# A change to a kernel

A Trainium2 kernel in raw Bass. Each change is traced through the code before it is run; then its result is given, and at the end why.

## The inputs

From the reference program:

~~~python
D_MODEL = 1024
BATCH = 1
SEQ = 256
DEPTH = 4
DEC_BATCH = 8
DEC_SEQ = 8
PAST_LEN = 2048
PAGE_SIZE = 128
N_MIXERS = 4
EPS = 1e-6
CHUNK = 128
D_A = D_MODEL
A_GROUPS = 8
A_GDIM = D_A // A_GROUPS
POOL_WINDOWS = (2, 4, 8, 16)
POOL_GROUPS = len(POOL_WINDOWS)
POOL_GDIM = D_MODEL // POOL_GROUPS
POOL_BUF = max(POOL_WINDOWS) - 1
D_C = D_MODEL
CONV_WIDTH = 31
CONV_BUF = CONV_WIDTH - 1
GDN_HEADS = 8
GDN_DK = 128
GDN_DV = 128
GDN_CONV = 4
GDN_BUF = GDN_CONV - 1
GDN_QKV = GDN_HEADS * (2 * GDN_DK + GDN_DV)
GDN_CHUNK = 64
D_FF = 2816
FFN_CONV = 3
FFN_BUF = FFN_CONV - 1
N_A = (DEPTH + 3) // 4
N_B = (DEPTH + 2) // 4
N_C = (DEPTH + 1) // 4
N_D = DEPTH // 4
kernel_name = 'hybrid_chunkmlp_pool_conformer_gdn_step'
F32 = jnp.float32
~~~

The reference program's inputs, by name, type and shape:

~~~text
x_prompt: float32 [1, 256, 1024]
x_sample: float32 [8, 8, 1024]
state_pool: float32 [1, 8, 15, 1024]
state_conv: float32 [1, 8, 30, 1024]
state_gdn_conv: float32 [1, 8, 3, 3072]
state_gdn_S: float32 [1, 8, 8, 128, 128]
state_ffn_conv: float32 [4, 8, 2, 2816]
norm_mix_g: float32 [4, 1024]
norm_ffn_g: float32 [4, 1024]
norm_final_g: float32 [1024]
a_w_in: float32 [1, 1024, 2048]
a_b_in: float32 [1, 2048]
a_ln_g: float32 [1, 1024]
a_ln_b: float32 [1, 1024]
a_w_s: float32 [1, 8, 128, 128]
a_b_s: float32 [1, 8, 128]
a_w_out: float32 [1, 1024, 1024]
b_w_grp: float32 [1, 4, 256, 256]
b_scale: float32 [1, 1024]
c_w_pw1: float32 [1, 1024, 2048]
c_b_pw1: float32 [1, 2048]
c_w_dw: float32 [1, 31, 1024]
c_b_dw: float32 [1, 1024]
c_ln_g: float32 [1, 1024]
c_ln_b: float32 [1, 1024]
c_w_pw2: float32 [1, 1024, 1024]
c_b_pw2: float32 [1, 1024]
d_w_qkv: float32 [1, 1024, 3072]
d_w_conv: float32 [1, 4, 3072]
d_w_ab: float32 [1, 1024, 16]
d_dt_bias: float32 [1, 8]
d_a_log: float32 [1, 8]
d_w_g: float32 [1, 1024, 1024]
d_o_norm_g: float32 [1, 128]
d_w_out: float32 [1, 1024, 1024]
f_w_up: float32 [4, 1024, 5632]
f_w_dw: float32 [4, 3, 2816]
f_b_dw: float32 [4, 2816]
f_w_down: float32 [4, 2816, 1024]
~~~

## The kernel

This version passes the check below. Parts that the changes do not touch are left out, as marked.

~~~python
from contextlib import ExitStack
import concourse.bass as bass
from concourse import mybir
F32 = mybir.dt.float32
F32R = mybir.dt.float32r
ACT = mybir.ActivationFunctionType
ALU = mybir.AluOpType
P = 128
D = 1024
KT = D // P
SEQ, NB, DEC = 256, 8, 8
NT = SEQ + NB * DEC
DEPTH = 4
DFF = 2816
FT = DFF // P
PARTS = ((0, 6), (6, 11), (11, 17), (17, 22))
EPS = 1e-6
SLOTS = 4
# ... lines 19 to 22 left out
DVETAPS = tuple(CONVW - p - a for p, a in zip(PETAPS, ACTTAPS))
POOLW = (2, 4, 8, 16)
XPARTS = ((0, 2), (2, 5), (5, 8))
CHUNK = 64
CHUNKS = SEQ // CHUNK
# ... lines 28 to 33 stand in the diff
def _columns():
    at, out = 0, {}
# ... lines 36 to 50 left out
START, _u = {}, 0
for _n, _l, _c, _w in PHASES:
    START[_n, _l] = _u
# ... lines 54 to 69 left out
class Steps:
    def __init__(self, eng, sem):
        self.eng, self.sem, self.n, self.off = eng, sem, 0, 0
    def mark(self, ins):
        ins.then_inc(self.sem, 1)
        self.n += 1
    def wait(self, but=0):
        self.eng.wait_ge(self.sem, self.off + (self.n - but))
    def enter(self, b, first, per):
        self.at, self.per = self.n, per
# ... lines 80 to 86 left out
def trunk_kernel(nc, t, out, layers=DEPTH):
    ctx = ExitStack()
    with ctx:
        def sb(name, shape, dt=F32):
            return ctx.enter_context(nc.sbuf_tensor(name, shape, dt))
        def sem(name):
            return ctx.enter_context(nc.semaphore(name))
        bank = [ctx.enter_context(nc.psum_tensor(f"bank{i}", [P, 512], F32)) for i in range(8)]
        acc = bank[:4]
        stat = bank[4]
        mixb = bank[5:8]
        raw = [sb(f"raw{i}", [P, UNIT]) for i in range(SLOTS)]
# ... lines 99 to 110 left out
        GT = nc.alloc_sbuf_tensor_at("GT", [P, KT * NT], F32, offset=nc.sbuf_base - 4 * FT * NT)
# ... lines 112 to 115 left out
        R = sb("R", [P, NT])
# ... lines 117 to 132 left out
        raw_full = [sem(f"raw_full{i}") for i in range(SLOTS)]
        hi_ready, lo_ready, unit_done = sem("hi_ready"), sem("lo_ready"), sem("unit_done")
        half_ready = sem("half_ready")
        evac = sem("psum_evacuated")
# ... lines 137 to 166 left out
        conv_taps, vf_ready, gated = sem("conv_taps"), sem("vf_ready"), sem("gated")
# ... lines 168 to 170 left out
        qk_ready, qk_hist, qk_tail = sem("qk_ready"), sem("qk_history"), sem("qk_tail")
        ab_v, ab_a, ab_t = sem("ab_vector"), sem("ab_scalar"), sem("ab_tensor")
# ... lines 173 to 181 left out
        sv_done, vs_ready, vs_turned, vns_ready = sem("sv_done"), sem("vs_ready"), sem("vs_turned"), sem("vns_ready")
        vx_ready, sdec_ready, sx_done, ss_ready = sem("vx_ready"), sem("sdec_ready"), sem("sx_done"), sem("ss_ready")
# ... lines 184 to 189 stand in the diff
        y_ready, y_stored, fout, stored = sem("y_ready"), sem("y_stored"), sem("fout"), sem("stored")
        def col(name, i=0):
            at = COL[name] + i if isinstance(i, int) else i + COL[name]
            return par[:, at:at + 1] if isinstance(at, int) else par[:, bass.ds(at, 1)]
        def tile_of(buf, m, width=NT):
            return buf[:, m * width:(m + 1) * width] if isinstance(m, int) else buf[:, bass.ds(m * width, width)]
        def prompt(ap):
            return ap[:, 0:SEQ]
# ... lines 198 to 213 left out
        at = 2 * KT * NT
# ... lines 215 to 223 left out
        at = KT * (2 * NB + 1) * 15
# ... lines 225 to 257 left out
        SS = two(NB * P)
# ... lines 259 to 273 left out
        dec, QT, eg = fsil, [a[:, 0:NT] for a in ftap], tmb
# ... lines 275 to 280 left out
        AB, XG, G1, RW, RN = kh[0], kh[1], LT[0], LT[1], TT[0]
        gT, KD = TT[1], kw[0]
# ... lines 283 to 286 left out
        scr_g = nc.dram_tensor("scr_g", [HEADS, 2, NT], F32).ap()
        scr_n = nc.dram_tensor("scr_n", [2 * HEADS, NT], F32).ap()
        GDN_STORED = 18 + 1 + 2 * HEADS
        ZEROS = 9 + len(zeroed) + len(VNs)
        BETA, GC, KDEC, EG = 0, 32, 64, 96
        C_BETA, C_GC, C_KDEC, C_EG, C_BEG = (HEADS * i for i in range(5))
        def tile3(ap):
            return ap.rearrange("p (n t) -> p n t", n=3)
        def bcast(ap, n, w):
# ... lines 296 to 302 stand in the diff
        NORMS = 2 * layers
# ... lines 304 to 306 left out
        def _(sp):
# ... lines 308 to 310 left out
            def load(name, l, b, k):
# ... lines 312 to 316 left out
                if name == "b_grp":
                    sp.dma_start(raw[k][:, 0:4 * P].rearrange("p (u n) -> p u n", u=2),
                                 arr[2 * k:2 * k + 2].rearrange("u p n -> p u n")).then_inc(raw_full[k], 16)
                    return
                if name == "f_down":
                    a, z = PARTS[k][0] * P, PARTS[k][1] * P
                    src = arr[b, :, a:z] if isinstance(b, int) else \
                        arr[bass.ds(b, 1), :, a:z].rearrange("a p n -> (a p) n")
                else:
                    z, a = arr.shape[-1], 0
                    src = arr[b * 4 + k, :, :] if isinstance(b, int) else \
                        arr[bass.ds(b * 4 + k, 1), :, :].rearrange("a p n -> (a p) n")
                sp.dma_start(raw[k][:, 0:z - a], src).then_inc(raw_full[k], 16)
            def load_vg(j):
# ... lines 331 to 337 stand in the diff
                    sp.wait_ge(lo_ready, START["d_vg", 3] + 10)
                    src = t["d_vg"][4 * b + 3, :, :]
                else:
                    sp.wait_ge(late_lo, b)
                    sp.wait_ge(par_in, 16)
                    src = t["d_vg"][bass.ds(b * 4 + 3, 1), :, :].rearrange("a p n -> (a p) n")
# ... lines 344 to 349 stand in the diff
                sp.dma_start(scr_n, RN[0:2 * HEADS, 0:NT]).then_inc(rows_stored, 16)
            def gdn_state_stores(b):
                for x in range(2):
# ... lines 353 to 355 left out
                    for name, buf in (("gdn_Sp", Sst[x]), ("gdn_Ss", SS[x])):
                        dst = out[name][h] if isinstance(h, int) else \
                            out[name][bass.ds(h, 1), :, :].rearrange("a p n -> (a p) n")
                        sp.dma_start(dst, buf).then_inc(stored, 16)
            def gdn_row_loads(b):
                for x in range(2):
                    h = b * 2 + x
                    if isinstance(b, int):
                        if x == 0:
                            sp.wait_ge(rows_stored, 48)
                            sp.wait_ge(lo_ready, START["d_vg", 3] + 12)
# ... lines 367 to 377 left out
                    sp.dma_start(raw[2 + x][:, 0:2 * NT], srcs[0].partition_broadcast(P)).then_inc(rows_in[x], 16)
                    sp.dma_start(gcb[x], srcs[1].partition_broadcast(P)).then_inc(rows_in[x], 16)
                    sp.dma_start(beb[x], srcs[2].partition_broadcast(P)).then_inc(rows_in[x], 16)
            def gdn_state_loads(b):
                for x in range(2):
# ... lines 383 to 389 left out
                    sp.dma_start(SS[x], src).then_inc(states_in[x], 16)
            for name, l, n, w in phases:
# ... lines 392 to 413 left out
                if name == "d_ab":
# ... lines 415 to 417 left out
                    sp.wait_ge(unit_done, START["d_ab", 3])
# ... lines 419 to 425 left out
                if name == "d_vg":
# ... lines 427 to 434 stand in the diff
                        load_gate(b)
# ... lines 436 to 439 left out
                if name == "d_out":
                    sp.wait_ge(late_lo, 4)
                    load(name, l, 0, 1)
                    sp.wait_ge(kq_ready, HEADS)
                    sp.wait_ge(eg_ready, HEADS)
                    sp.wait_ge(diff_ready, HEADS)
                    sp.wait_ge(diffi_ready, HEADS)
# ... lines 447 to 449 left out
                    sp.wait_ge(qk_tail, 24)
# ... lines 451 to 456 left out
                if name == "f_up" and l == 2:
# ... lines 458 to 461 left out
                    for m in range(KT):
                        z = tile_of(zpad, m, CW)
                        sp.dma_start(out["conv_p"][m], z[:, SEQ:SEQ + 30]).then_inc(stored, 16)
                        sp.dma_start(out["conv_s"][m], in_pad(z, 30, DEC, 30)).then_inc(stored, 16)
# ... lines 466 to 471 left out
                if name == "f_up":
                    if l == 0:
                        sp.wait_ge(unit_done, START["f_up", 0] + 1)
# ... lines 475 to 497 left out
        def _(pool):
# ... lines 499 to 506 left out
            def split_lo(u, k, w):
                pool.wait_ge(hi_ready, u + 1)
                if not isinstance(u, int) or u >= SLOTS:
                    pool.wait_ge(unit_done, u - (SLOTS - 1))
                half = w // P // 2 * P
                pool.tensor_tensor(wlo[k][:, 0:half], raw[k][:, 0:half], whi[k][:, 0:half].bitcast(F32),
                                   ALU.subtract).then_inc(half_ready, 1)
                pool.tensor_tensor(wlo[k][:, half:w], raw[k][:, half:w], whi[k][:, half:w].bitcast(F32),
                                   ALU.subtract).then_inc(lo_ready, 1)
# ... lines 516 to 551 left out
            def head_lo(h):
                for x in range(2):
                    pool.wait_ge(h_hi, h + (htile(3, False) + x + 1))
                    pool.tensor_tensor(tile_of(Hl, h + x), hbuf[x][:, :], tile_of(Hh, h + x).bitcast(F32),
                                       ALU.subtract).then_inc(h_ready, 1)
# ... lines 557 to 562 left out
            def gate_low(b):
                pool.wait_ge(late_hi, b + 1)
                pool.tensor_tensor(wlo[1][:, :], raw[1][:, :], whi[1][:, :].bitcast(F32), ALU.subtract).then_inc(late_lo, 1)
            def gdn_pair(b, last=False):
                for x in range(2):
# ... lines 568 to 570 left out
                    pool.tensor_tensor(WQ[x][:, 0:NT], qh[x][:, 0:NT], eg[x][:, :], ALU.mult).then_inc(qe_ready, 1)
                if isinstance(b, int) and b == 0:
                    pool.wait_ge(masks_ready, 2)
                for lev in range(5):
                    n = 3 if lev < 2 else 2
                    for x in range(2):
                        if lev == 0:
                            pool.wait_ge(l_ready, b * 2 + (x + 1))
                            pool.wait_ge(tt_ready, b * 2 + (x + 1))
                        pool.tensor_tensor(LV[x][lev].rearrange("p (n t) -> p n t", n=n),
# ... lines 581 to 588 stand in the diff
                        h = b * 2 + x
                        pool.wait_ge(nd_ready, h + 1)
                        pool.tensor_tensor(dec[x][:, 0:NT], mstrict[:, 0:NT], ndif[x], ALU.subtract).then_inc(diff_ready, 1)
                        pool.wait_ge(qt_ready, h + 1)
                        pool.tensor_tensor(deci[x], mincl[:, 0:NT], ndif[x], ALU.subtract).then_inc(diffi_ready, 1)
                    gate_low(b + 1)
# ... lines 595 to 602 stand in the diff
                    if isinstance(b, int) and h == 0:
                        pool.wait_ge(mseq_ready, 1)
                    pool.tensor_tensor(sampled(VX[x][:, 0:512], NB // 2), bcast(VNs[x], NB // 2, P),
                                       mseq[:, 0:NB // 2].rearrange("p (b t) -> p b t", t=1).to_broadcast([P, NB // 2, P]),
# ... lines 607 to 612 stand in the diff
                n, o = B[0:64, BANDN:BANDO], B[0:120, BANDO:BW]
                G.mark(pool.memset(B[:, 16:BW], 1.0 / w))
                G.mark(pool.tensor_copy(B[:, 0:16], par[:, COL["inv"] + 16 * g:COL["inv"] + 16 * g + 16]))
                G.wait()
                G.mark(pool.affine_select(out=x, in_=x, compare_op=ALU.is_ge, fill=0.0, base=0,
                                          pattern=[[1, P + 16]], channel_multiplier=-1))
                G.mark(pool.affine_select(out=y, in_=y, compare_op=ALU.is_ge, fill=0.0, base=0,
                                          pattern=[[1, P]], channel_multiplier=-1))
                n3, o3 = sampled(n), sampled(o)
# ... lines 622 to 625 left out
                G.wait()
# ... lines 627 to 632 left out
                pool.affine_select(out=o3, in_=o3, compare_op=ALU.is_ge, fill=0.0, base=14,
                                   pattern=[[15, NB], [0, DEC]], channel_multiplier=-1).then_inc(band_ready, 1)
                G.wait()
                G.mark(pool.affine_select(out=n3, in_=n3, compare_op=ALU.is_ge, fill=0.0, base=w - 1,
                                          pattern=[[-DEC, NB], [-1, DEC]], channel_multiplier=1))
                pool.tensor_tensor(x[:, 0:P], x[:, 0:P], ident[:, :], ALU.subtract).then_inc(band_ready, 1)
                pool.tensor_tensor(y, y, ident[:, :], ALU.subtract).then_inc(band_ready, 1)
                G.wait()
                pool.tensor_tensor(n, n, ident[0:64, 0:64], ALU.subtract).then_inc(band_ready, 1)
            def pool_copies(m):
                x, new = tile_of(Gf, m), pnew[:, m * 135:(m + 1) * 135]
                pool.wait_ge(g_hi, 2 * KT + m + 1)
                pool.tensor_copy(new[:, 0:15], x[:, SEQ - 15:SEQ]).then_inc(pool_copied, 1)
# ... lines 646 to 659 left out
            for name, l, n, w in phases:
                u0, first = START[name, l], 0
                if name == "a_in":
                    pool.wait_ge(half_ready, 2)
                    pool.wait_ge(lo_ready, 2)
                    for k in range(2, 8):
                        split_lo(k, k % 4, w)
                    first = 2
                    pool.wait_ge(mix_in, 48)
                    for ap, width in ((wsT, 128), (wbd, 64)):
                        v = ap.rearrange("p (g i) -> p g i", i=width)
                        pool.affine_select(out=v, in_=v, compare_op=ALU.is_ge, fill=0.0, base=0,
# ... lines 672 to 680 stand in the diff
                    pool.tensor_tensor(mseq[:, 0:NB // 2], mseq[:, 0:NB // 2], mseq[:, NB // 2:NB], ALU.add).then_inc(mseq_ready, 1)
                    scaled_keys(0)
                    gdn_pair(0)
                    with pool.Fori(1, 3) as b:
# ... lines 685 to 750 left out
        def _(pe):
# ... lines 752 to 942 left out
            if layers > 2:
                u0 = START["c_pw1", 2]
                def glu_units(m):
                    for v in range(2):
# ... lines 947 to 949 left out
                        else:
                            pe.wait_ge(evac, u - 1)
# ... lines 952 to 993 left out
                for m in range(3, KT):
                    pe.wait_ge(evac, u0 + m - 2)
                    unit(u0 + m, m % 4, Hh, Hl, acc[m % 4][:, 0:NT], range(KT))
                ffn(2)
            if layers > 3:
                u0 = START["d_ab", 3]
                pe.wait_ge(evac, u0 - 4)
# ... lines 1001 to 1015 left out
                for k in range(4):
                    pe.wait_ge(evac, u0 - 4 if k < 3 else u0)
# ... lines 1018 to 1025 left out
                for k in range(12):
# ... lines 1027 to 1029 left out
                    if k == 4:
                        pe.wait_ge(consts, ZEROS)
                        pe.wait_ge(ab_v, G_READY)
                        turn(mixb[2], G1).then_inc(ab_t, 1)
                    if k == 5:
                        pe.wait_ge(ab_a, GT_READY)
                        for c in range(3):
# ... lines 1037 to 1047 stand in the diff
                pe.wait_ge(ab_a, COLS_READY)
# ... lines 1049 to 1055 stand in the diff
                    def T(ap, c, w=P):
                        return ap[:, c * P:c * P + w]
                    def gate(a, z):
                        if a == 0:
                            pe.wait_ge(late_hi, b + 1)
                            pe.wait_ge(late_lo, b + 1)
                        for i in range(a, z):
                            kt, part = i // 3, i % 3
                            w = (whi[1], whi[1], wlo[1])[part][:, kt * P:(kt + 1) * P]
                            ins = nc.tensor.matmul(bank[5][:, 0:NT], w, tile_of((Gh, Gl, Gh)[part], kt),
                                                   start=i == 0, stop=i == 3 * KT - 1)
                        if z == 3 * KT:
                            ins.then_inc(late_done, 1)
# ... lines 1069 to 1086 left out
                    for x in range(2):
                        h = b * 2 + x
# ... lines 1089 to 1099 stand in the diff
                        if lev == 0:
                            pe.wait_ge(t_ready, b * 2 + (x + 1))
# ... lines 1102 to 1124 left out
                            ins = nc.tensor.matmul(T(bank[4 * x + 2], c), T(Bm[x], c), T(TT[x], c), start=True, stop=True)
                        ins.then_inc(tb_done, 1)
# ... lines 1127 to 1133 stand in the diff
                                keys_by_queries(1, bank[6])
                            if lev < 4:
                                change(lev, x)
# ... lines 1137 to 1143 stand in the diff
                        pe.wait_ge(qt_ready, b * 2 + (x + 1))
                        for c in T3:
# ... lines 1146 to 1216 left out
                u0, h0 = START["d_out", 3], htile(3, False)
# ... lines 1218 to 1222 left out
                for m in range(4, KT):
                    pe.wait_ge(evac, u0 + m - 2)
# ... lines 1225 to 1243 left out
        def _(act):
# ... lines 1245 to 1453 left out
            if layers > 2:
                u0 = START["c_pw1", 2]
                for m in range(KT):
# ... lines 1457 to 1469 left out
                    nc.scalar.activation(rep[:, 0:32, :], overlapped(z), ACT.Copy).then_inc(rep_ready, 1)
# ... lines 1471 to 1485 left out
                nc.scalar.activation(sd[:, :], acc[3][:, 0:NT], ACT.Sqrt, scale=1.0 / D, bias=eps[:, 0:1]).then_inc(ln_std, 1)
# ... lines 1487 to 1496 left out
            if layers > 3:
# ... lines 1498 to 1504 left out
                def qk_history(n, st, i):
                    nc.scalar.activation(in_pad(fpad[i], 3, 0, 3), sampled(tile_of(fst, st, 24)),
                                         ACT.Copy).then_inc(qk_hist, 1)
                def qk_body(b, first=False, last=False):
                    for k in range(4):
                        n, i = b * 4 + k, k % 2
                        st = b * 6 + (k // 2 * 3 + k % 2)
# ... lines 1512 to 1523 left out
                        nc.scalar.activation(sample(tile_of(qk, n)), rest, ACT.Silu).then_inc(qk_ready, 1)
                        new = tile_of(fnew, st, 27).rearrange("p (b t) -> p b t", b=NB + 1)
                        nc.scalar.activation(new, tails(fpad[i], 3), ACT.Copy).then_inc(qk_tail, 1)
# ... lines 1527 to 1536 left out
                qk_body(3, last=True)
                u0 = START["d_vg", 3]
                def gate_high(b):
                    act.wait_ge(late_in, b * 16 + 16)
                    if isinstance(b, int) and b == 0:
                        act.wait_ge(unit_done, START["d_vg", 3] + 10)
                    else:
                        act.wait_ge(late_done, b)
# ... lines 1545 to 1555 stand in the diff
                        square(15, 1)
                    act.wait_ge(conv_taps, n + 1)
                    separate(h)
                    at = padded_at(3)
                    rest = ftq[x][:, at:at + NB * 11].rearrange("p (b t) -> p b t", b=NB)[:, :, 0:DEC]
                    nc.scalar.activation(prompt(tile_of(VT, h)), ftq[x][:, 0:SEQ], ACT.Silu)
# ... lines 1562 to 1606 stand in the diff
                        dst = dec[k % 2][:, 0:NT] if k < 2 else deci[k % 2]
                        nc.scalar.activation(dst, dst, ACT.Exp).then_inc(decay_ready, 1)
                def growth(b):
                    for x in range(2):
                        act.wait_ge(rows_in[x], b * 48 + 48)
                        nc.scalar.activation(eg[x][:, :], gcb[x], ACT.Exp).then_inc(eg_ready, 1)
                def values(b):
                    for x in range(2):
                        separate(b)
# ... lines 1616 to 1621 stand in the diff
                nc.scalar.activation(mlev[5], mixb[0][:, 0:P], ACT.Copy).then_inc(masks_ready, 1)
                decays(0)
                def gdn_pair(b, last=False):
# ... lines 1625 to 1635 left out
                    for x in range(2):
                        act.wait_ge(t_turned, b * 2 + (x + 1))
                        nc.scalar.activation(Tm[x], bank[4 * x][:, 0:TW], ACT.Copy).then_inc(t_ready, 1)
                        if x == 0:
                            values_scaled(0)
                    for lev in range(5):
                        w = (3 if lev < 2 else 2) * P
                        for x in range(2):
                            act.wait_ge(lt_done, b * 10 + (2 * lev + x + 1))
                            nc.scalar.activation(Bm[x][:, 0:w], bank[4 * x][:, 0:w], ACT.Copy).then_inc(b_ready, 1)
# ... lines 1646 to 1651 left out
                    def gated_late():
                        act.wait_ge(late_evac, b + 1)
                        separate(b)
                        nc.scalar.activation(tile_of(GT, b * 2 + 1), tile_of(GT, b * 2 + 1), ACT.Silu).then_inc(gated, 1)
# ... lines 1656 to 1681 left out
                    if not last:
                        act.wait_ge(s_ready, b * 8 + 8)
                        act.wait_ge(sdec_ready, b * 2 + 2)
# ... lines 1685 to 1701 left out
        def _(dve):
            S = Steps(dve, dve_steps)
            vec = nc.vector
            def hidden_lo(t_, kt, i):
                dve.wait_ge(h_hi, t_ + 1)
                vec.tensor_tensor(tile_of(Hl, kt), hbuf[i][:, :], tile_of(Hh, kt).bitcast(F32),
                                  ALU.subtract).then_inc(h_ready, 1)
# ... lines 1709 to 1946 left out
            if layers > 2:
# ... lines 1948 to 1969 left out
                def taps(m, first, end):
                    last = DVETAPS[m] - 1
                    if first == 0:
                        dve.wait_ge(rep_ready, m + 1)
                    for k in range(first, end):
# ... lines 1975 to 1980 left out
                        else:
                            ins = vec.scalar_tensor_tensor(out=o if k < last else blocks(tile_of(Z3, m)), in0=src,
                                                           scalar=w, in1=o, op0=ALU.mult, op1=ALU.add)
                        S.mark(ins)
                    if first <= last < end:
                        z = tile_of(Z3, m)
                        S.wait()
                        S.mark(vec.tensor_tensor(z, z, taken[1 - last % 2][:, 0:NT], ALU.add))
                def combine(m):
                    dve.wait_ge(conv_done, m + 1)
                    S.wait()
                    z = tile_of(Z3, m)
                    ins = vec.tensor_tensor(z, z, mixb[m % 2][:, 0:NT], ALU.add)
                    if m == KT - 1:
                        S.mark(ins)
                        S.wait()
                        dve.wait_ge(prod_sums, 4 * m + 7)
                        ins = vec.tensor_tensor(z, z, product_slots(m)[1], ALU.add)
# ... lines 1999 to 2020 left out
                for m in range(KT):
                    if m >= 2:
                        dve.wait_ge(h_mid, h0 + m - 1)
                    vec.tensor_tensor(tmp[m % 2][:, :], tile_of(Z3, m), R[:, :], ALU.mult).then_inc(ca_done, 1)
# ... lines 2025 to 2030 left out
            if layers > 3:
# ... lines 2032 to 2040 left out
                dve.wait_ge(unit_done, START["d_ab", 3] + 4)
                vec.tensor_tensor(AB[:, 0:NT], acc[3][:, 0:NT], R[:, :], ALU.mult).then_inc(evac, 4)
                dve.wait_ge(evac, START["d_ab", 3] + 4)
                vec.tensor_scalar(XG[:, 0:NT], AB[:, 0:NT], col("d_dt"), None, ALU.add).then_inc(ab_v, 1)
                dve.wait_ge(ab_v, 1)
                vec.scalar_tensor_tensor(out=KD[:, 0:NT], in0=XG[:, 0:NT], scalar=-1.0, in1=XG[:, 0:NT],
                                         op0=ALU.mult, op1=ALU.max).then_inc(ab_v, 1)
                def qk_front(u, n, k, i, st):
                    at, w = padded_at(3), QW - 3
                    fp, ft = fpad[i], ftq[i][:, 0:w]
                    dve.wait_ge(unit_done, u + 1)
                    dve.wait_ge(qk_hist, n + 1)
                    S.mark(vec.tensor_tensor(fp[:, 3:at], prompt(acc[k]), prompt(R), ALU.mult))
                    vec.tensor_tensor(in_pad(fp, 3, 3, DEC), sample(acc[k]), sample(R), ALU.mult).then_inc(evac, 1)
                    dve.wait_ge(evac, u + 1)
                    S.wait()
                    S.mark(vec.tensor_scalar(ft, fp[:, 0:w], col("d_cw", st * 4), None, ALU.mult))
                    for c in range(1, 4):
                        S.wait()
                        ins = vec.scalar_tensor_tensor(out=ft, in0=fp[:, c:w + c], scalar=col("d_cw", st * 4 + c),
                                                       in1=ft, op0=ALU.mult, op1=ALU.add)
                        if c < 3:
                            S.mark(ins)
                    ins.then_inc(conv_taps, 1)
                def qk_body(b, halves=(0, 1, 2, 3)):
                    u0 = START["d_qk", 3]
                    for k in halves:
                        qk_front(b * 4 + (u0 + k), b * 4 + k, k, k % 2, b * 6 + (k // 2 * 3 + k % 2))
                qk_body(0)
                with dve.Fori(1, 4) as b:
# ... lines 2071 to 2117 stand in the diff
                def keys(b, x):
# ... lines 2119 to 2123 left out
                def differences(b, x, dst, mask):
# ... lines 2125 to 2127 left out
                    for c in range(3):
# ... lines 2129 to 2131 left out
                        ins = vec.scalar_tensor_tensor(out=dst[x][:, a:z], in0=gcb[x][:, a:z], scalar=sc, in1=mask[:, a:z],
# ... lines 2133 to 2136 left out
                def head_invert(h, x, i):
                    dve.wait_ge(osd_ready, h + (x + 1))
                    q = sq[x][:, NT // 4 * i:NT // 4 * (i + 1)]
                    S.mark(vec.reciprocal(q, q))
                def head_scale(h, x):
                    S.wait()
                    dve.wait_ge(og_ready, h + (x + 1))
                    vec.tensor_tensor(hbuf[x][:, :], hbuf[x][:, :], sq[x][:, 0:NT], ALU.mult).then_inc(h_mid, 1)
                S.wait()
# ... lines 2146 to 2151 stand in the diff
                def gdn_pair(b, last=False):
                    later = not (isinstance(b, int) and b == 0)
                    for x in range(2):
# ... lines 2155 to 2160 left out
                        S.wait()
                        vec.tensor_tensor(tile3(TT[x]), bcast(ident[:, :], 3, P), tile3(Bm[x]), ALU.subtract)\
                            .then_inc(tt_ready, 1)
                    for x in range(2):
                        h, (ba, bb, bc, bd) = b * 2 + x, bank[4 * x:4 * x + 4]
                        dve.wait_ge(kv_turned, h + 1)
                        for dst, src, name in ((kw[x], bc, C_BEG), (kdec[x], bc, C_KDEC)):
                            ins = vec.tensor_tensor(tile3(dst), tile3(src[:, 0:TW]), column(name, h).to_broadcast([P, 3, P]),
# ... lines 2169 to 2173 left out
                    for lev in range(5):
# ... lines 2175 to 2192 left out
                        if lev == 4:
                            dve.wait_ge(late_done, b + 1)
                            vec.tensor_tensor(tile_of(GT, b * 2 + 1), bank[5][:, 0:NT], R[:, :], ALU.mult).then_inc(late_evac, 1)
# ... lines 2196 to 2201 left out
                    for c in range(CHUNKS):
                        r = c % 2 * CHUNK
                        for x in range(2):
# ... lines 2205 to 2208 left out
                            vec.tensor_copy(VN[x][r:r + CHUNK, c * P:(c + 1) * P],
                                            bank[4 * x + 1][r:r + CHUNK, c * P:(c + 1) * P]).then_inc(vn_ready, 1)
# ... lines 2211 to 2239 left out
                    for x in range(2):
                        h = b * 2 + x
                        dve.wait_ge(sx_done, h + 1)
                        dve.wait_ge(sdec_ready, h + 1)
                        S.mark(vec.tensor_tensor(SS[x][:, 0:512], SS[x][:, 0:512], bank[4 * x][:, :], ALU.add))
                        vec.tensor_tensor(SS[x][:, 512:1024], SS[x][:, 512:1024], bank[4 * x + 1][:, :], ALU.add)\
                            .then_inc(ss_ready, 1)
                        dve.wait_ge(osq_ready, h + 1)
# ... lines 2248 to 2253 stand in the diff
                with dve.Fori(1, 3) as b:
# ... lines 2255 to 2267 left out
            vec.reciprocal(R[:, 0:3], sd[:, 0:3]).then_inc(end_inverse, 1)
# ... lines 2269 to 2343 left out
    lev = [((j // (2 * s) == q // (2 * s)) & (j % (2 * s) >= s) & (q % (2 * s) < s)) for s in (2, 4, 8, 16, 32)]
    lev = [(j // 2 == q // 2) & (j < q)] + lev
# ... lines 2346 to 2363 left out
        return np.ascontiguousarray(a).reshape(shape).astype(np.float32, copy=False)
# ... lines 2365 to 2393 left out
~~~

## The check

Each version is built for the chip and then run in the instruction-level simulator with its race detector on. The run must end, and the outputs must be finite and agree with the reference within bounds. A version can fail by a data race, a semaphore race, a deadlock, NaN or inf, wrong values, a read of memory that it has not written, or a refusal by the build. The simulator fills memory that was never written with NaN and refuses most reads of bytes that still belong to an earlier tile. The race detector takes semaphore waits and drains, with what follows from them, as order. Queue order serves between TensorE's matmuls and transposes, except in the row-tile case below; on another engine it does not order a compute instruction's write after an earlier compute instruction's read, whatever the distance. It also counts as data races, when nothing orders them, two engines on one PSUM bank and 32-partition quadrant, reads included; two matmuls from different row tiles of one tiling mode into one bank and quadrant; and two Pool instructions in which different Q7 cores both read or both write the same 16 partitions, the cores being counted from each operand's start partition. A wait on an engine's compute instruction covers its earlier compute instructions. Most reads of SBUF or PSUM bytes last written under another tensor's name are refused, padding included.

## Change 1, to the kernel above

~~~diff
--- before.py
+++ after.py
@@ -28,6 +28,7 @@
 TW = 3 * P
 HEADS = 8
 UNIT = KT * P
+VG = ("v0", "g0", "v1", "v2", "g2", "v3", "v4", "v5", "v6", "v7", "g4", "g6")
 def padded(h):
     return h + SEQ + NB * (h + DEC)
 FW, PW, CW, QW = padded(2), padded(15), padded(30), padded(3)
@@ -184,6 +185,7 @@
         vn_ready, ws_done, su_done, s_ready = sem("vn_ready"), sem("ws_done"), sem("su_done"), sem("s_ready")
         o_done, osq_ready, osum_done, osd_ready = sem("o_done"), sem("osq_ready"), sem("osum_done"), sem("osd_ready")
         mseq_ready = sem("mseq_ready")
+        cum_ready, cum_done, gc_ready = sem("cum_ready"), sem("cum_done"), sem("gc_ready")
         late_in, late_hi, late_lo = sem("late_in"), sem("late_hi"), sem("late_lo")
         late_done, late_evac = sem("late_done"), sem("late_evac")
         end_std, end_inverse, end_spread = sem("end_std"), sem("end_inverse"), sem("end_spread")
@@ -296,7 +298,7 @@
             return ap.rearrange("p (n t) -> p n t", n=1).to_broadcast([P, n, w])
         def sampled(ap, n=NB):
             return ap.rearrange("p (b t) -> p b t", b=n)
-        G_READY, RW_READY, RN_READY, ROWS_READY = 3, 4, 5, 6
+        G_READY, RN_READY, ROWS_READY = 3, 4, 5
         LN_READY, GT_READY, BETA_READY, SQRT_READY, RW_READY_A, COLS_READY = 3, 4, 5, 7, 9, 10
         PAIR_STEPS = 14
         block = ctx.enter_context(nc.Block())
@@ -331,7 +333,9 @@
                 u, k = START["d_vg", 3] + j, j % 4
                 sp.wait_ge(half_ready, u - (SLOTS - 1))
                 sp.wait_ge(lo_ready, u - (SLOTS - 1))
-                sp.dma_start(raw[k][:, 0:UNIT], t["d_vg"][j // 3 * 4 + j % 3, :, :]).then_inc(raw_full[k], 16)
+                h = int(VG[j][1])
+                at = h // 2 * 4 + h % 2 * 2 + (VG[j][0] == "g")
+                sp.dma_start(raw[k][:, 0:UNIT], t["d_vg"][at, :, :]).then_inc(raw_full[k], 16)
             def load_gate(b):
                 if isinstance(b, int):
                     sp.wait_ge(half_ready, START["d_vg", 3] + 10)
@@ -344,6 +348,7 @@
                 sp.dma_start(raw[1][:, 0:UNIT], src).then_inc(late_in, 16)
             def gdn_stores():
                 sp.wait_ge(ab_v, ROWS_READY)
+                sp.wait_ge(gc_ready, 1)
                 sp.wait_ge(ab_a, BETA_READY)
                 sp.dma_start(scr_g[:, 0, :], RW[GC:GC + HEADS, 0:NT]).then_inc(rows_stored, 16)
                 sp.dma_start(scr_g[:, 1, :], RW[BETA:BETA + HEADS, 0:NT]).then_inc(rows_stored, 16)
@@ -427,8 +432,8 @@
                     for j in range(n):
                         load_vg(j)
                     load("d_out", l, 0, 0)
+                    gdn_stores()
                     load_gate(0)
-                    gdn_stores()
                     gdn_row_loads(0)
                     gdn_state_loads(0)
                     with sp.Fori(1, 4) as b:
@@ -581,8 +586,7 @@
                                            LT[x][:, 0:n * P].rearrange("p (n t) -> p n t", n=n),
                                            bcast(mlev[lev + 1], n, P), ALU.mult).then_inc(lv_ready, 1)
                 if last:
-                    for k in range(1, 4):
-                        split_lo(START["d_out", 3] + k, k, UNIT)
+                    split_lo(START["d_out", 3] + 1, 1, UNIT)
                 else:
                     scaled_keys(b + 1)
                     for x in range(2):
@@ -595,8 +599,8 @@
                 for x in range(2):
                     h = b * 2 + x
                     pool.wait_ge(sv_done, h + 1)
-                    last = sampled(eg[x][:, SEQ:NT])[:, :, DEC - 1:DEC].to_broadcast([P, NB, P])
-                    pool.tensor_tensor(sampled(SS[x]), sampled(SS[x]), last, ALU.mult).then_inc(sdec_ready, 1)
+                    grown = sampled(eg[x][:, SEQ:NT])[:, :, DEC - 1:DEC].to_broadcast([P, NB, P])
+                    pool.tensor_tensor(sampled(SS[x]), sampled(SS[x]), grown, ALU.mult).then_inc(sdec_ready, 1)
                 for x in range(2):
                     h = b * 2 + x
                     pool.wait_ge(vns_ready, h + 1)
@@ -607,6 +611,9 @@
                                        ALU.mult).then_inc(vx_ready, 1)
                 if not (isinstance(b, int) and b == 0):
                     head_lo(b * 2 - 2)
+                if last:
+                    for k in range(2, 4):
+                        split_lo(START["d_out", 3] + k, k, UNIT)
             def pooling_bands(g):
                 w, B = POOLW[g], band[g]
                 x, y = B[:, BAND0:BAND1], B[:, BAND1:BANDN]
@@ -672,9 +679,15 @@
                                            pattern=[[0, KT], [1, width]], channel_multiplier=-1)\
                             .then_inc(consts, 1)
                 if name == "d_vg":
-                    with pool.Fori(0, 3) as b:
-                        for k in range(4):
-                            split_lo(b * 4 + (u0 + k), k, UNIT)
+                    for k in range(10):
+                        split_lo(u0 + k, k % 4, UNIT)
+                    pool.wait_ge(cum_ready, 1)
+                    for a, n_, w_ in ((0, CHUNKS, CHUNK), (SEQ, NB, DEC)):
+                        g = G1[:, a:a + n_ * w_].rearrange("p (n t) -> p n t", n=n_)
+                        pool.tensor_tensor(KD[:, a:a + n_ * w_].rearrange("p (n t) -> p n t", n=n_),
+                                           g[:, :, w_ - 1:w_].to_broadcast([P, n_, w_]), g, ALU.subtract).then_inc(cum_done, 1)
+                    for k in range(10, 12):
+                        split_lo(u0 + k, k % 4, UNIT)
                     split_lo(START["d_out", 3], 0, UNIT)
                     gate_low(0)
                     pool.wait_ge(gdn_in, 32)
@@ -1037,11 +1050,11 @@
                             ins = nc.tensor.matmul(mixb[2][:, c * P:(c + 1) * P], gT[:, c * P:(c + 1) * P],
                                                    mincl[:, c * P:(c + 1) * P], start=True, stop=True)
                         ins.then_inc(ab_t, 1)
-                    if k == 9:
+                    if k == 6:
                         pe.wait_ge(ab_v, RN_READY)
                         turn(mixb[0], rnc, w=16).then_inc(ab_t, 1)
-                    if k == 10:
-                        pe.wait_ge(ab_v, RW_READY)
+                    if k == 9:
+                        pe.wait_ge(cum_done, 2)
                         pe.wait_ge(ab_a, RW_READY_A)
                         turn(mixb[2], RW).then_inc(ab_t, 1)
                 pe.wait_ge(ab_v, ROWS_READY)
@@ -1049,7 +1062,7 @@
                 for i in range(1, 6):
                     dst = mixb[2][:, (i - 1) * P:i * P] if i < 5 else mixb[0][:, 0:P]
                     nc.tensor.transpose(dst, mlev[i], ident[:, :]).then_inc(masks_turned, 1)
-                pe.wait_ge(evac, u0 + 12)
+                pe.wait_ge(evac, u0 + 10)
                 pe.wait_ge(qk_ready, 24)
                 def gdn_pair(b):
                     T3 = range(3)
@@ -1089,11 +1102,12 @@
                         if not isinstance(b, int):
                             pe.wait_ge(osd_ready, b * 2 + (x - 1))
                             pe.wait_ge(og_ready, b * 2 + (x - 1))
+                        if isinstance(b, int) and x == 0:
+                            pe.wait_ge(evac, START["d_vg", 3] + 12)
                         turn(bank[4 * x + 2], kh[x])
                         pe.wait_ge(vf_ready, h + 1)
                         turn(bank[4 * x + 3], vf[x]).then_inc(kv_turned, 1)
-                        if x == 1:
-                            gate(0, 3)
+                        gate(*((0, 3), (3, 8))[x])
                         pe.wait_ge(tt_ready, h + 1)
                         turn(bank[4 * x], TT[x]).then_inc(t_turned, 1)
                     def below(lev, x):
@@ -1127,7 +1141,7 @@
                     for lev in range(5):
                         for x in range(2):
                             below(lev, x)
-                        gate(*((3, 5), (7, 9), (12, 14), (17, 19), (22, 24))[lev])
+                        gate(*((8, 9), (11, 12), (14, 15), (17, 18), (20, 24))[lev])
                         for x in range(2):
                             if lev == 0 and x == 1:
                                 pe.wait_ge(kv_scaled, b * 2 + 2)
@@ -1137,7 +1151,7 @@
                             else:
                                 last_change_turned(x)
                         if lev < 4:
-                            gate(*((5, 7), (9, 12), (14, 17), (19, 22))[lev])
+                            gate(*((9, 11), (12, 14), (15, 17), (18, 20))[lev])
                     for x in range(2):
                         ba, bb, bc, bd = bank[4 * x:4 * x + 4]
                         pe.wait_ge(inv_ready, b * 10 + (9 + x))
@@ -1545,11 +1559,10 @@
                     nc.scalar.activation(whi[1][:, :], raw[1][:, :], ACT.Copy).then_inc(late_hi, 1)
                 def ring_hi(u):
                     split_hi(u, 16 * (u // 4 + 1), u % 4, UNIT)
-                def vg_half(b, x):
-                    h, uv = b * 2 + x, u0 + 3 * b + 2 * x
-                    n, st = b * 2 + (16 + x), b * 6 + (3 * x + 2)
-                    if h < HEADS - 1:
-                        ring_hi(uv + 3)
+                def value(h):
+                    j, x = VG.index(f"v{h}"), h % 2
+                    n, st = 16 + h, h // 2 * 6 + 3 * x + 2
+                    ring_hi(u0 + j + 3)
                     if h == 0:
                         act.wait_ge(qk_ready, 16)
                         act.wait_ge(l2sums, 14)
@@ -1562,45 +1575,50 @@
                     nc.scalar.activation(sample(tile_of(VT, h)), rest, ACT.Silu).then_inc(qk_ready, 1)
                     new = tile_of(fnew, st, 27).rearrange("p (b t) -> p b t", b=NB + 1)
                     nc.scalar.activation(new, tails(fpad[x], 3), ACT.Copy).then_inc(qk_tail, 1)
-                    if b < 3:
+                    if h < HEADS - 2:
                         qk_history(n + 2, st + 6, x)
-                    if x == 0:
-                        if b < 3:
-                            ring_hi(uv + 4)
-                        else:
-                            gate_high(0)
-                        act.wait_ge(evac, uv + 2)
-                        nc.scalar.activation(tile_of(GT, h), tile_of(GT, h), ACT.Silu).then_inc(gated, 1)
-                vg_half(0, 0)
+                def gate(h):
+                    j = VG.index(f"g{h}")
+                    if j < 10:
+                        ring_hi(u0 + j + 3)
+                    act.wait_ge(evac, u0 + j + 1)
+                    nc.scalar.activation(tile_of(GT, h), tile_of(GT, h), ACT.Silu).then_inc(gated, 1)
+                value(0)
+                gate(0)
                 act.wait_ge(ab_v, 2)
                 nc.scalar.activation(KD[:, 0:NT], KD[:, 0:NT], ACT.Exp, scale=-1.0).then_inc(ab_a, 1)
                 nc.scalar.activation(dc[:, 0:1], col("d_al"), ACT.Exp).then_inc(ab_a, 1)
                 act.wait_ge(ab_a, 1)
                 nc.scalar.activation(KD[:, 0:NT], KD[:, 0:NT], ACT.Ln, bias=ones[:, 0:1]).then_inc(ab_a, 1)
-                vg_half(0, 1)
-                vg_half(1, 0)
+                value(1)
+                value(2)
+                gate(2)
                 act.wait_ge(ab_t, 1)
                 nc.scalar.activation(gT, mixb[2][:, 0:TW], ACT.Copy).then_inc(ab_a, 1)
                 act.wait_ge(consts, ZEROS)
                 act.wait_ge(ab_v, 1)
                 nc.scalar.activation(RW[0:32, 0:NT], AB[0:32, 0:NT], ACT.Sigmoid).then_inc(ab_a, 1)
-                vg_half(1, 1)
                 act.wait_ge(l2sums, 16)
                 ns = mixb[0][:, 0:48].rearrange("p (c two) -> p c two", two=2)
                 rs = rnc.rearrange("p (c two) -> p c two", two=2)
                 nc.scalar.activation(rs[:, :, 0], ns[:, :, 0], ACT.Sqrt, scale=float(P), bias=dc[:, 1:2]).then_inc(ab_a, 1)
                 nc.scalar.activation(rs[:, :, 1], ns[:, :, 1], ACT.Sqrt, bias=eps[:, 0:1]).then_inc(ab_a, 1)
-                vg_half(2, 0)
-                act.wait_ge(ab_v, RW_READY)
+                value(3)
+                act.wait_ge(cum_ready, 1)
+                nc.scalar.activation(RW[GC:GC + 32, 0:NT], G1[GC:GC + 32, 0:NT], ACT.Copy).then_inc(gc_ready, 1)
+                value(4)
+                act.wait_ge(cum_done, 2)
                 nc.scalar.activation(RW[EG:EG + 32, 0:NT], G1[EG:EG + 32, 0:NT], ACT.Exp).then_inc(ab_a, 1)
                 nc.scalar.activation(RW[KDEC:KDEC + 32, 0:NT], KD[KDEC:KDEC + 32, 0:NT], ACT.Exp).then_inc(ab_a, 1)
-                vg_half(2, 1)
+                value(5)
+                value(6)
                 act.wait_ge(ab_t, 4)
                 nc.scalar.activation(cols.rearrange("p (n f h) -> p n f h", n=3, f=5)[:, :, 0:4, :],
                                      mixb[2][:, 0:TW].rearrange("p (n f h) -> p n f h", n=3, f=4)[:, :, :, 0:HEADS],
                                      ACT.Copy).then_inc(ab_a, 1)
-                vg_half(3, 0)
-                vg_half(3, 1)
+                value(7)
+                gate_high(0)
+                gate(4)
                 def decays(b):
                     for k in range(4):
                         act.wait_ge((diff_ready, diffi_ready)[k // 2], b * 2 + (k % 2 + 1))
@@ -1616,6 +1634,7 @@
                         nc.scalar.activation(vf[x][:, 0:NT], tile_of(VT, b * 2 + x), ACT.Copy).then_inc(vf_ready, 1)
                 act.wait_ge(qk_ready, 24)
                 values(0)
+                gate(6)
                 growth(0)
                 act.wait_ge(masks_turned, 5)
                 nc.scalar.activation(dmask[:, P:5 * P], mixb[2][:, :], ACT.Copy).then_inc(masks_ready, 1)
@@ -2071,47 +2090,43 @@
                     S.enter(b, 1, 4 * 4)
                     qk_body(b)
                 S.leave(1, 3)
-                def vg_half(b, x):
-                    uv, h = START["d_vg", 3] + 3 * b + 2 * x, b * 2 + x
-                    qk_front(uv, b * 2 + (16 + x), uv % 4, x, b * 6 + (3 * x + 2))
-                    if x == 0:
-                        dve.wait_ge(unit_done, uv + 2)
-                        vec.tensor_tensor(tile_of(GT, h), acc[(uv + 1) % 4][:, 0:NT], R[:, :], ALU.mult).then_inc(evac, 1)
-                vg_half(0, 0)
-                vg_half(0, 1)
+                def value(h):
+                    u, x = START["d_vg", 3] + VG.index(f"v{h}"), h % 2
+                    qk_front(u, 16 + h, u % 4, x, h // 2 * 6 + 3 * x + 2)
+                def gate(h):
+                    u = START["d_vg", 3] + VG.index(f"g{h}")
+                    dve.wait_ge(unit_done, u + 1)
+                    vec.tensor_tensor(tile_of(GT, h), acc[u % 4][:, 0:NT], R[:, :], ALU.mult).then_inc(evac, 1)
+                value(0)
+                gate(0)
+                value(1)
                 dve.wait_ge(ab_a, LN_READY)
                 S.mark(vec.scalar_tensor_tensor(out=KD[:, 0:NT], in0=XG[:, 0:NT], scalar=0.0, in1=KD[:, 0:NT],
                                                 op0=ALU.max, op1=ALU.add))
                 S.wait()
                 vec.tensor_scalar(G1[:, 0:NT], KD[:, 0:NT], dc[:, 0:1], -1.0, ALU.mult, ALU.mult).then_inc(ab_v, 1)
-                vg_half(1, 0)
-                vg_half(1, 1)
+                value(2)
+                gate(2)
+                value(3)
                 dve.wait_ge(ab_t, 2)
-                S.mark(vec.tensor_copy(G1[:, 0:NT], mixb[2][:, 0:NT]))
-                S.wait()
-                for a, n, w in ((0, CHUNKS, CHUNK), (SEQ, NB, DEC)):
-                    g = G1[:, a:a + n * w].rearrange("p (n t) -> p n t", n=n)
-                    S.mark(vec.tensor_tensor(KD[:, a:a + n * w].rearrange("p (n t) -> p n t", n=n),
-                                             g[:, :, w - 1:w].to_broadcast([P, n, w]), g, ALU.subtract))
-                vec.tensor_copy(RW[GC:GC + 32, 0:NT], G1[GC:GC + 32, 0:NT]).then_inc(ab_v, 1)
-                vg_half(2, 0)
+                vec.tensor_copy(G1[:, 0:NT], mixb[2][:, 0:NT]).then_inc(cum_ready, 1)
                 dve.wait_ge(ab_a, SQRT_READY)
                 vec.reciprocal(rnc, rnc).then_inc(ab_v, 1)
-                vg_half(2, 1)
+                value(4)
+                dve.wait_ge(ab_t, 3)
+                vec.tensor_copy(RN[0:16, 0:NT], mixb[0][0:16, 0:NT]).then_inc(ab_v, 1)
+                value(5)
                 mneg = dmask[:, 6 * P:6 * P + 2 * TW]
                 S.mark(vec.tensor_scalar(mneg, mneg, 1e30, 1e30, ALU.mult, ALU.subtract))
-                dve.wait_ge(ab_t, 3)
-                vec.tensor_copy(RN[0:16, 0:NT], mixb[0][0:16, 0:NT]).then_inc(ab_v, 1)
-                vg_half(3, 0)
+                value(6)
+                value(7)
                 dve.wait_ge(ab_a, COLS_READY)
                 S.wait()
                 c3 = tile3(cols)
                 S.mark(vec.tensor_tensor(c3[:, :, C_BEG:C_BEG + HEADS], c3[:, :, C_BETA:C_BETA + HEADS],
                                          c3[:, :, C_EG:C_EG + HEADS], ALU.mult))
-                vg_half(3, 1)
+                gate(4)
                 dve.wait_ge(rows_stored, 48)
-                dve.wait_ge(qk_tail, 24)
-                dve.wait_ge(gated, 4)
                 def column(name, h):
                     a = tile3(cols)
                     return a[:, :, name + h:name + h + 1] if isinstance(h, int) else a[:, :, bass.ds(h + name, 1)]
@@ -2146,6 +2161,8 @@
                 keys(0, 0)
                 keys(0, 1)
                 queries(0)
+                gate(6)
+                dve.wait_ge(qk_tail, 24)
                 for dst, mask in ((dec, mstrict), (deci, mincl)):
                     for x in range(2):
                         differences(0, x, dst, mask)
@@ -2248,6 +2265,8 @@
                         dve.wait_ge(h_ready, h + (htile(3, False) - 1))
                         if x == 1:
                             dve.wait_ge(gated, b + 5)
+                        elif isinstance(b, int) and b == 0:
+                            dve.wait_ge(gated, 4)
                         vec.scalar_tensor_tensor(out=hbuf[x][:, :], in0=bank[4 * x + 3][:, 0:NT], scalar=col("d_on"),
                                                  in1=tile_of(GT, h), op0=ALU.mult, op1=ALU.mult).then_inc(og_ready, 1)
                 gdn_pair(0)
~~~

### Trace

1. Hunks in order.
 - `VG`: a 12-entry order of value and gate units; the old order was v,g,v per pair.
 - New semaphores `cum_ready`, `cum_done`, `gc_ready`. `RW_READY` disappears; `RN_READY`=4, `ROWS_READY`=5.
 - SP: `load_vg` index from `VG`; `gdn_stores` waits `gc_ready` and moves before `load_gate(0)`.
 - Pool: `split_lo` of d_out units 2 and 3 moves to the end of the last pair; `last` becomes `grown`; d_vg is unrolled, with KD differences inserted after ten splits.
 - PE: turn of `rnc` at k=6, turn of RW at k=9, `evac` wait u0+10, then u0+12 inside the pair; `gate` ranges change.
 - ACT and DVE: `vg_half` becomes `value`/`gate`; the G1 copy, KD and RW GC work is redistributed; waits on `gated` and `qk_tail` move.

2. Does the `d_vg` index match? Old j=0,1,2 gave rows 0,1,2 of a pair: v(2b), g(2b), v(2b+1). New: v0 is 0, g0 is 1, v1 is 0+2=2, v2 is 4, g2 is 5, v3 is 6, v7 is 12+2=14, g4 is 9, g6 is 13. Row 4b+3 stays the late gate. All agree.

3. `ring_hi` on ACT must cover units 3 to 11 in order. Calls: value(0) j=0 gives 3; gate(0) j=1 gives 4; value(1) 5; value(2) 6; gate(2) j=4 gives 7; v3 8; v4 9; v5 10; v6 11; v7 j=9 gives unit 12, the d_out unit 0. gate(4) j=10 and gate(6) j=11 skip it. The old code gave uv+3 for h<7: h=6 has uv=9, giving unit 12; 13 was `gate_high(0)`. The totals agree, and `gate_high(0)` still follows unit 12. Its wait, `unit_done` at START+10, means that unit index 9 in slot 1 is consumed; 9%4=1, as before.

4. The `qk_history` condition `h < HEADS - 2` equals b<3. Its st+6 and n+2 match the old ones. The `qk_ready`, `qk_tail`, `conv_taps` counts run in n order 16..23 on both engines.

5. `evac` increments follow the DVE order v0 g0 v1 v2 g2 v3 v4 v5 v6 v7 g4 g6, which is `VG`. `gate(h)` on ACT waits u0+j+1, which matches. acc banks follow u%4: g4 is j=10 in bank 2, g6 is j=11 in bank 3. `qk_front` waits `evac` u+1 after its own increment, consistent.

6. `ab_v` counts: XG 1, KD max 2, G1 3 (`G_READY`), reciprocal 4 (`RN_READY`), RN copy 5 (`ROWS_READY`). The old RW copy was 4 and went to `gc_ready`. `ab_a`: Exp 1, dc 2, Ln 3, gT 4, Sigmoid 5, Sqrt 6, 7, EG 8, KDEC 9, cols 10. Unchanged. `ab_t`: G1 turn 1, cumulative 2, rnc 3, RW 4. The order at k=4, 5, 6, 9 holds.

7. Deadlock search around k=5. PE at k=5 waits `ab_a`≥4, the gT copy, which ACT issues after value(2) and gate(2). gate(2) needs `evac` u0+5, so DVE gate(2) needs unit j=4. If the check precedes unit k, units 0..4 are done: met. ACT's `ring_hi` by then covers up to 7. The G1 turn at k=4 needs DVE's G1, issued after value(1) (j=2): met. DVE value(2) (j=3) follows.

8. k=6: PE waits `ab_v`≥4, the reciprocal, after DVE value(3) (unit 5), `ab_t`≥2 (k=5) and `ab_a`≥7, where ACT's Sqrts follow Sigmoid and precede value(3). Units up to 5 are done. ACT's Sqrts need `l2sums` 16, from the earlier qk work, and value(0) already needs 14. The last two sums sit on left-out PE lines; the old order required 16 before ACT's vg_half(2,0), while unit 6 there needed `ring_hi` from vg_half(1,1). Now `ring_hi(8)` is in value(3), after the wait; PE has units to 7. If the sum is issued after a unit up to k=5, it is met; the last qk squares are `square(15, 1)` within ACT value(0), so the sums follow soon. The printed lines do not place them exactly.

9. mixb[0] at k=6: the rnc turn writes bank5, which held `ns` l2 sums. ACT reads `ns` before `ab_a` 7, and PE reaches the turn through `ab_v` 4, after `SQRT_READY`. Ordered.

10. k=9: PE waits `cum_done`≥2 and `ab_a`≥9. ACT EG/KDEC follow value(4) (j=6, unit 6). Pool's KD work comes after `split_lo` of ten units, 0..9. Pool's split of unit 9 needs `hi_ready` for unit 9, made by ACT's `ring_hi(u0+9)`, in value(4), which precedes ACT's wait on `cum_done`. It also needs `unit_done` u-3, so unit 6 complete: PE reaches k=9 after units up to 8. `raw` slot loads need SP: unit 9 load needs lo/half of u-3. No cycle. Value(4) needs `conv_taps` from DVE unit 6; DVE gets there after the reciprocal. Good.

11. Does unit k=8 on PE need anything ACT has behind `cum_done`? Unit 8's hi is in value(3), unit 9's in value(4). Unit 10's hi is in value(5), after the KDEC Exp, and PE needs it only after k=9. Closed.

12. KD on Pool: reads G1 after `cum_ready`, writes `kw[0]` storage. G1's copy waits `ab_t` 2. The former reader of KD, the DVE G1 scaling, precedes `cum_ready` on the same DVE; a DVE wait covers earlier ones. The G1 turn by PE ended by `ab_t` 1, covered by 2. The Pool operands are SBUF, no PSUM. The two Pool instructions write disjoint columns and start at one partition, so every core stays on its own partitions.

13. ACT's RW GC copy reads G1 after `cum_ready`, increments `gc_ready`. PE's RW turn waits `ab_a` 9; ACT's earlier copy is covered. SP waits `gc_ready`. RW[EG] reads G1 after `cum_done`, after `cum_ready`. Then mixb[2]: DVE copied it for G1 before `cum_ready`, and PE's RW turn follows `cum_done` 2. Ordered.

14. RN copy on DVE reads mixb[0] at `ab_t` 3; masks on PE wait `ab_v` `ROWS_READY` before overwriting mixb[0] and mixb[2]. mixb[2]'s cols copy: PE already waits `COLS_READY`. Fine. RN is `TT[0]`, G1 `LT[0]`, RW `LT[1]`, KD `kw[0]`: pair writers come after DVE's `rows_stored` 48 and `COLS_READY`. DVE writes kw after that; ACT's KDEC Exp is within `ab_a` 10.

15. SP: `gdn_stores` now precedes `load_gate(0)`. It needs `ab_v` 5, `gc_ready`, `ab_a` 5: DVE's RN copy follows value(4), needing PE k=6. Nothing of those waits on the gate load. All d_vg loads and d_out unit 0 are earlier; the d_out 0 load needs slot 0's unit 8 split, which Pool issues before `cum`. Closed.

16. PE waits `evac` u0+10 and starts pair 0 before banks of g4 (acc[2]=bank2) and g6 (bank3) are evacuated. `turn(bank[4*x+2])` for x=0 is bank2, guarded by u0+12. Earlier left-out PE lines 1069-1086 may use banks 0, 1, 4, 6, 7. Does DVE's gate(6) depend on those? DVE issues keys(0,0), keys(0,1), queries(0), gate(6). Keys need kh from qk and row loads, `rows_in`; gate(6) needs unit 12 done. SP's `gdn_row_loads` waits `lo_ready` +12: Pool's splits 10 and 11, needing `hi` of 11 in value(6). No PE pair work is needed. `below`/kh products after `kh` could need only banks; the kv turn waits for both.

17. `gate(0,3)` at x=0 writes bank5 (mixb[0]) and needs `late_hi`, `late_lo` 1. Bank5 held mask 5, which ACT copies as `mlev[5]` (`masks_ready`). Old `gate(0,3)` ran at x=1, after `vf_ready` and `kv` turns. Is there a wait ordering ACT's mixb[0] read before PE's new earlier write? ACT order: values(0), gate(6), growth(0), masks copies, decays(0). `vf_ready` from values(0) precedes the mask copies, so `vf_ready` 1 does not cover them; nor `vf_ready` 2, which the old code had. A covering wait must therefore come from elsewhere, such as `decay_ready` through DVE's Bm. In the old code gate(0,3) preceded `tt_ready`(x=1) but followed `tt_ready`(x=0) in trip x=0: TT comes from DVE's Bm, which uses `decays`, after the mask copies. That was the cover.

18. Now in x=0 the order is: turn kh, `vf_ready`, turn vf, gate(0,3), then `pe.wait_ge(tt_ready, h + 1)`. So gate(0,3) precedes `tt_ready` 1. Do other waits cover it? `evac` +12 comes from DVE gate(6), before `differences`; it does not follow ACT's masks copy. Lines 1069-1086, before the loop, hold the key products; their waits are left out. They may include the masks wait, but `kh`/qh readiness does not derive from ACT's mask copy in the printed lines.

19. Could bank5 be guarded by `masks_ready` within the key products? `keys_by_queries(1, bank[6])` shows bank6 used in the level loop, and mask blocks 1-4 sit in mixb[2]=bank7, which `turn(bank[4 * x + 3], vf[x])` at x=1 would overwrite. A wait on `masks_ready` for bank7 is plausible in the left-out lines, but none is printed; bank 4..7 reuse at x=1 such as `turn(bank[7], vf[1])` is likewise after `tt_ready` 1. The only printed cover for bank5 is the one moved past.

20. The rest: DVE `gated` 4 before og for b=0, x=0; x=1 uses b+5. The `evac`/gate part counts 0-3,3-8,8-9,9-11,11-12,12-14,14-15,15-17,17-18,18-20,20-24 are contiguous. Pool's later splits 2 and 3 come after `head_lo`; `d_out` units 2 and 3 need them later, and PE's pair does not. DVE's `qk_tail` wait still precedes `differences`.

21. Forecast: counts, indices and cycles close. The weak place is `gate(0,3)` at x=0: PE's matmul into bank5 against ACT's read of `mixb[0][:, 0:P]`, whose printed cover, `tt_ready` 1, now comes after it. A data race is the expected first failure, unless a left-out PE wait covers it.

Verdict before the run: it fails with a data race (chance of passing: 42 in 100).

### Result

The version passed the check. It also gave the right result on a Trainium2 chip.

## Why change 1 passed

A near version failed with a data race:

~~~text
RaceCondition: Serialization hazard (Pool instruction with Q7 core 2 reading SBUF partitions 32-47 then Pool instruction with Q7 core 0 reading SBUF partitions 32-47): the earlier instruction is Pool instruction #771 and engine Pool is only synchronized with Pool instructions through #761 when the current instruction issues; two Q7 cores both reading, or both writing, the same 16 SBUF partitions at the same time can corrupt data and hang the Pool engine (seen on trn2 hardware). Make the Pool engine wait for the earlier instruction's completion before it issues the current one.
Earlier instruction:
[cut]
~~~

From that version to this one (the hunks that bear on the fault; one other is left out):

~~~diff
--- before.py
+++ after.py
@@ -186,5 +186,5 @@
         o_done, osq_ready, osum_done, osd_ready = sem("o_done"), sem("osq_ready"), sem("osum_done"), sem("osd_ready")
         mseq_ready = sem("mseq_ready")
-        cum_ready, cum_done = sem("cum_ready"), sem("cum_done")
+        cum_ready, cum_done, gc_ready = sem("cum_ready"), sem("cum_done"), sem("gc_ready")
         late_in, late_hi, late_lo = sem("late_in"), sem("late_hi"), sem("late_lo")
         late_done, late_evac = sem("late_done"), sem("late_evac")
@@ -349,5 +349,5 @@
             def gdn_stores():
                 sp.wait_ge(ab_v, ROWS_READY)
-                sp.wait_ge(cum_done, 3)
+                sp.wait_ge(gc_ready, 1)
                 sp.wait_ge(ab_a, BETA_READY)
                 sp.dma_start(scr_g[:, 0, :], RW[GC:GC + HEADS, 0:NT]).then_inc(rows_stored, 16)
@@ -687,5 +687,4 @@
                         pool.tensor_tensor(KD[:, a:a + n_ * w_].rearrange("p (n t) -> p n t", n=n_),
                                            g[:, :, w_ - 1:w_].to_broadcast([P, n_, w_]), g, ALU.subtract).then_inc(cum_done, 1)
-                    pool.tensor_copy(RW[GC:GC + 32, 0:NT], G1[GC:GC + 32, 0:NT]).then_inc(cum_done, 1)
                     for k in range(10, 12):
                         split_lo(u0 + k, k % 4, UNIT)
@@ -1056,5 +1055,5 @@
                         turn(mixb[0], rnc, w=16).then_inc(ab_t, 1)
                     if k == 9:
-                        pe.wait_ge(cum_done, 3)
+                        pe.wait_ge(cum_done, 2)
                         pe.wait_ge(ab_a, RW_READY_A)
                         turn(mixb[2], RW).then_inc(ab_t, 1)
@@ -1606,6 +1605,8 @@
                 nc.scalar.activation(rs[:, :, 1], ns[:, :, 1], ACT.Sqrt, bias=eps[:, 0:1]).then_inc(ab_a, 1)
                 value(3)
+                act.wait_ge(cum_ready, 1)
+                nc.scalar.activation(RW[GC:GC + 32, 0:NT], G1[GC:GC + 32, 0:NT], ACT.Copy).then_inc(gc_ready, 1)
                 value(4)
-                act.wait_ge(cum_done, 3)
+                act.wait_ge(cum_done, 2)
                 nc.scalar.activation(RW[EG:EG + 32, 0:NT], G1[EG:EG + 32, 0:NT], ACT.Exp).then_inc(ab_a, 1)
                 nc.scalar.activation(RW[KDEC:KDEC + 32, 0:NT], KD[KDEC:KDEC + 32, 0:NT], ACT.Exp).then_inc(ab_a, 1)
~~~

The place most easily broken is the moved cumulative-gate work. Pool now computes `KD` with two `pool.tensor_tensor` calls on `G1[:, a:a + n_ * w_]`. All their operands start at partition 0, like the neighbouring `split_lo` operands, so each Q7 core keeps to its own 16 partitions.

The near version put a third Pool instruction straight after them, `pool.tensor_copy(RW[GC:GC + 32, 0:NT], G1[GC:GC + 32, 0:NT])`, with `GC` = 32. Cores count from the operand's start partition, so core 0 reads 32-47, which core 2 reads in a start-0 instruction. The message names exactly that overlap. The pair is likely a `KD` subtraction and this copy, and Pool was synchronized only through #761, not #771.

Here the copy is an ACT activation ending in `.then_inc(gc_ready, 1)`, behind `act.wait_ge(cum_ready, 1)`, so that Pool pair is gone. Consumers follow: SP has `sp.wait_ge(gc_ready, 1)`, `cum_done` is awaited at 2, matching the two subtractions, and PE's `ab_a` wait at `RW_READY_A` covers the earlier ACT copy.

The rule comes from the check and the message. The Trainium skill's GPSIMD page agrees that consecutive Pool instructions are no barrier between cores.

The trace in hindsight. Steps 17 and 19 went wrong, and with them the forecast of step 21. Step 17 said `TT` "comes from DVE's Bm, which uses `decays`, after the mask copies", and made `tt_ready` the old cover for bank 5. The printed lines show `TT` made from `Bm`, but not how `Bm` depends on `decays`, so that cover was assumed. Step 19 called that cover printed although it admitted that a wait on `masks_ready` was plausible, and step 21 still turned a missing printed cover into the forecast. The passing version has no such race in the simulator; which wait orders `gate(0, 3)` after ACT's read of `mixb[0][:, 0:P]` is not shown.

Step 12 did close the Pool risk by the common start partition, in one clause. The printed `RW[GC:GC + 32, 0:NT]` copy on ACT, with `GC` = 32, would have shown why the engine choice matters.

Step 10 is off by one: `pool.wait_ge(unit_done, u - (SLOTS - 1))` for unit 9 needs count `u0` + 6, so relative units through 5, not 6. Its conclusion stands. Step 16 slips likewise: `gate(6)` waits for the count `u0` + 12, so relative unit 11, not 12. Step 8 names the wrong old call: `vg_half(1, 0)`, with `uv` = `u0` + 3, made `ring_hi` for unit 6, and `vg_half(1, 1)` made it for unit 8.

To carry over. When elementwise work moves to Pool, compare the start partitions of neighbouring Pool operands, reads included: where an operand starting at partition 32 beside one starting at 0 makes different cores both read or both write the same 16 partitions, the pair needs a completion wait or an explicit drain between them, or another engine.
